# A change to a kernel

A Trainium2 kernel in raw Bass. Each change is traced through the code before it is run; then its result is given, and at the end why.

## The inputs

From the reference program:

~~~python
D_MODEL = 1024
BATCH = 1
SEQ = 2048
DEPTH = 2
DEC_BATCH = 8
DEC_SEQ = 8
PAST_LEN = 16384
PAGE_SIZE = 128
N_EVEN = (DEPTH + 1) // 2
N_ODD = DEPTH // 2
RET_HEADS = 4
RET_DK = 64
RET_DV = 128
RET_CHUNK = 64
RET_ROPE_BASE = 10000.0
RET_Q = RET_HEADS * RET_DK
RET_V = RET_HEADS * RET_DV
RWKV_HEADS = 8
RWKV_N = 64
RWKV_W = RWKV_HEADS * RWKV_N
RWKV_LORA_W = 64
RWKV_LORA_A = 64
RWKV_GN_EPS = 64e-5
SHIFT_W = 3 * RWKV_W + RWKV_LORA_W + RWKV_LORA_A
GDN_HEADS = 8
GDN_DK = 128
GDN_DV = 128
GDN_CONV = 4
GDN_CHUNK = 64
GDN_QK = GDN_HEADS * GDN_DK
GDN_VW = GDN_HEADS * GDN_DV
GDN_QKV = 2 * GDN_QK + GDN_VW
E_IN = 2 * RET_Q + 2 * RET_V + SHIFT_W + RWKV_W
E_MIX = RET_V + RWKV_W
O_IN = GDN_QKV + GDN_VW + 2 * GDN_HEADS
O_MIX = GDN_VW
NORM_EPS = 1e-6
L2_EPS = 1e-12
kernel_name = 'hybrid_retention_rwkv7_gdn_step'
~~~

The reference program's inputs, by name, type and shape:

~~~text
x_prompt: float32 [1, 2048, 1024]
x_sample: float32 [8, 8, 1024]
state_ret: float32 [1, 8, 4, 64, 128]
state_rwkv: float32 [1, 8, 8, 64, 64]
state_shift: float32 [1, 8, 1664]
state_gdn: float32 [1, 8, 8, 128, 128]
state_conv: float32 [1, 8, 3, 3072]
norm_e: float32 [1, 1024]
w_in_e: float32 [1, 1024, 3712]
rwkv_mu: float32 [1, 1664]
rwkv_w0: float32 [1, 512]
rwkv_w2: float32 [1, 64, 512]
rwkv_a0: float32 [1, 512]
rwkv_a2: float32 [1, 64, 512]
rwkv_kk: float32 [1, 512]
rwkv_ka: float32 [1, 512]
rwkv_rk: float32 [1, 8, 64]
rwkv_ln_w: float32 [1, 512]
rwkv_ln_b: float32 [1, 512]
ret_norm_w: float32 [1, 512]
w_out_e: float32 [1, 1024, 1024]
norm_o: float32 [1, 1024]
w_in_o: float32 [1, 1024, 4112]
gdn_conv_w: float32 [1, 4, 3072]
gdn_a_log: float32 [1, 8]
gdn_dt_bias: float32 [1, 8]
gdn_norm_w: float32 [1, 128]
w_out_o: float32 [1, 1024, 1024]
final_norm: float32 [1024]
~~~

## The kernel

This version passes the check below. Parts that the changes do not touch are left out, as marked.

~~~python
import concourse.bass as bass
import numpy as np
from concourse import mybir
from contextlib import ExitStack
F32 = mybir.dt.float32
F32R = mybir.dt.float32r
ALU = mybir.AluOpType
ACT = mybir.ActivationFunctionType
AXX = mybir.AxisListType.X
P = 128
D = 1024
KD = D // P
SEQ, DEC_B, DEC_T = 2048, 8, 8
NS = DEC_B * DEC_T
PT = SEQ // P
# ... lines 16 to 19 left out
RH, RDK, RDV = 4, 64, 128
WH, WN = 8, 64
# ... lines 22 to 24 left out
GH, GD = 8, 128
# ... lines 26 to 39 left out
NCH = 5
CHN = 424
# ... lines 42 to 45 left out
def project_phase(nc, name, x, norm_row, w_in, tok_cols, gated, ch_blocks, tok_out, ch_out, taps, mix):
# ... lines 47 to 49 left out
    UW = max(n for _, n in units)
    PARTS = 4
    HK = KD // PARTS
    EARLY, BUFS, RAW, SLOTS, STAGES, XB = 2, 2, 4, 6, 4, 3
# ... lines 54 to 57 left out
    with ctx:
        def sb(n, shape):
            return ctx.enter_context(nc.sbuf_tensor(f"{name}_{n}", shape, F32))
        def sem(n):
            return new_semaphore(nc, sems, f"{name}_{n}")
        xnT_hi = sb("xnT_hi", [P, KD, XT])
        xnT_lo = sb("xnT_lo", [P, KD, XT])
        w_hi = [sb(f"w_hi{j}", [P, KD, UW]) for j in range(BUFS)]
        w_lo = [sb(f"w_lo{j}", [P, KD, UW]) for j in range(BUFS)]
# ... lines 67 to 83 left out
        slot = [ctx.enter_context(nc.psum_tensor(f"{name}_ps{j}", [P, 512], F32)) for j in range(SLOTS)]
        turned = ctx.enter_context(nc.psum_tensor(f"{name}_turned", [P, KD, P], F32))
        flat = turned[:].rearrange("p k c -> p (k c)")
        tanh = [flat[:, j * 512:j * 512 + CHN] for j in range(2)]
        s_w = [sem(f"raw{j}_loaded") for j in range(RAW)]
        s_wh = sem("weights_rounded")
        s_ws = sem("weights_split")
# ... lines 91 to 110 left out
        def products():
            for t in range(NT):
                for u in range(EARLY):
                    yield u, ("tok", t)
            for u in range(EARLY, n_tok):
                for t in range(NT):
                    yield u, ("tok", t)
            for u in range(n_tok, n_units):
                for b in range(units[u][1] // P):
                    for c in range(NCH):
                        yield u, ("ch", b, c)
# ... lines 122 to 132 left out
        READ, counts = {}, [0, 0]
# ... lines 134 to 209 left out
        def _(act):
            def A(o, i, f, **kw):
                return nc.scalar.activation(o, i, f, **kw)
# ... lines 213 to 223 left out
            def round_weights(u):
                if u >= BUFS:
                    act.wait_ge(s_full, LAST_OF[u - BUFS] + 1)
                n = units[u][1]
                for i, r, ks in parts(u):
                    act.wait_ge(s_w[r % RAW], 16 * (r // RAW + 1))
                    A(w_hi[u % BUFS][:, ks, 0:n].bitcast(F32R), raw[r % RAW][:, :, 0:n], ACT.Copy).then_inc(s_wh, 1)
            def gate(n, u):
# ... lines 232 to 234 left out
                to, ps = stage[n % STAGES], slot[n % SLOTS]
# ... lines 236 to 292 left out
        def _(dve):
# ... lines 294 to 301 left out
            def split_x(t):
                at = slice(t * P, (t + 1) * P)
# ... lines 304 to 306 left out
            def split_weights(u):
                n = units[u][1]
                for i, r, ks in parts(u):
                    dve.wait_ge(s_wh, r + 1)
                    nc.vector.tensor_tensor(w_lo[u % BUFS][:, ks, 0:n].bitcast(F32R), raw[r % RAW][:, :, 0:n],
                                            w_hi[u % BUFS][:, ks, 0:n], ALU.subtract).then_inc(s_ws, 1)
            def gate(n, u):
                g = gate_cols(u)
                dve.wait_ge(s_gt, GATE[n])
                to = stage[n % STAGES][:, 0:g]
                stt(to, to, 1.0, slot[n % SLOTS][:, 0:g], ALU.add, ALU.mult).then_inc(s_ev[1], 1)
            def convolve(n, c):
                i = n - FIRST_CH
                b, to = i // NCH, stage[n % STAGES]
                dve.wait_ge(s_ev[0], READ[n][1])
                stage_free(dve, n)
                for tap in range(taps):
                    k = cw[:, tap, b:b + 1]
                    at = c * CHN + tap
# ... lines 326 to 337 left out
            def conv_silu(n, c):
                i = n - FIRST_CH
                to = stage[n % STAGES][:, 0:conv_width(c)]
# ... lines 341 to 374 left out
        def _(pe):
# ... lines 376 to 382 left out
            def product(n, u, what):
# ... lines 384 to 389 left out
                for i, (xs, ws) in enumerate(((xnT_hi, w_hi), (xnT_hi, w_lo), (xnT_lo, w_hi))):
                    for k in range(KD):
                        if what[0] == "tok":
                            left = xs[:, k, what[1] * P:(what[1] + 1) * P]
                            right = ws[u % BUFS][:, k, 0:units[u][1]]
                        else:
                            left = ws[u % BUFS][:, k, what[1] * P:(what[1] + 1) * P]
                            right = xs[:, k, what[2] * CHN:(what[2] + 1) * CHN]
# ... lines 398 to 407 left out
def bc(ap, n):
    shape = list(ap.shape)
    return ap.unsqueeze(len(shape)).to_broadcast(shape + [n])
def bc1(ap, n):
    shape = list(ap.shape)
    return ap.unsqueeze(1).to_broadcast([shape[0], n] + shape[1:])
# ... lines 414 to 427 left out
        for half in range(2):
# ... lines 429 to 434 left out
Q = 32
# ... lines 436 to 457 left out
    half = RDK // 2
# ... lines 459 to 467 left out
def mix_even_phase(nc, t_in, out):
    ctx = ExitStack()
    sems = []
    with ctx:
        def sb(n, shape):
            return ctx.enter_context(nc.sbuf_tensor(f"me_{n}", shape, F32))
        def sem(n):
            return new_semaphore(nc, sems, f"me_{n}")
        H = WH
# ... lines 477 to 481 left out
        w_out = sb("w_out", [P, KD, D])
# ... lines 483 to 488 left out
        seqs = sb("seqs", [P, DEC_B])
# ... lines 490 to 505 left out
        tokK = [sb(f"tokK{j}", [P, 4, P]) for j in range(2)]
        tokV = [sb(f"tokV{j}", [P, H, WN]) for j in range(2)]
# ... lines 508 to 512 left out
        IL = sb("IL", [P, H, P])
        ILc = sb("ILc", [P, H, Q])
        TA = sb("TA", [P, H, 2, Q])
        XA = sb("XA", [P, H, Q])
        TB = sb("TB", [P, H, 2 * Q])
        X64 = sb("X64", [P, H, 2 * Q])
        TF = sb("TF", [P, H, P])
# ... lines 520 to 534 left out
        osq = sb("osq", [P, RH, RDV])
# ... lines 536 to 538 left out
        mix = sb("mix", [P, D])
        mixT = sb("mixT", [P, KD, P])
        def flat(ap):
            return ap.rearrange("p a c -> p (a c)")
# ... lines 543 to 550 left out
        bk = [ctx.enter_context(nc.psum_tensor(f"me_b{j}", [P, 512], F32)) for j in range(8)]
        A_, B_, C_, D_, BX, BY, BC = bk[3], bk[4], bk[2], bk[6], bk[7], bk[1], (bk[0], bk[5])
        def heads(ap, b):
            return ap[:].rearrange("p (h c) -> p h c", c=b)
        s_c = sem("constants_loaded")
        s_w = sem("output_weights_loaded")
# ... lines 557 to 561 left out
        E = {n: sem(n) for n in (
            "lin_ready lora0_ready lora1_ready tanh_ready lw_ready decays_ready exps_ready kk_raw squares_ready k_ready bonus_in "
            "factors_ready factors_turned tok_written sums_ready lengths_ready keys0_ready keys1_ready low_read first_T "
            "rotated qk_turned qkT_written q_scaled scores0_ready scores1_ready att_written ret_ready o_copied "
            "ret_delta0_ready ret_delta1_ready ret_state_new "
            "mga0_ready mga1_ready mga_read mgb0_ready mgb1_ready mgb_read g20_ready g21_ready g2_read "
# ... lines 568 to 586 left out
        s_m = sem("values_by_sequence_ready")
# ... lines 588 to 595 left out
        def await_(eng, name, n):
            if n >= 0:
                eng.wait_ge(E[name], n + 1)
# ... lines 599 to 770 left out
            def A(o, i, f, **kw):
                return nc.scalar.activation(o, i, f, **kw)
# ... lines 773 to 898 left out
        def _(dve):
            def tt(o, a, b, op):
                return nc.vector.tensor_tensor(o, a, b, op)
# ... lines 902 to 905 left out
            M, AD, SU = ALU.mult, ALU.add, ALU.subtract
# ... lines 907 to 953 left out
            def low_products(m):
# ... lines 955 to 960 left out
                for k in range(4):
                    at = slice(k * Q, (k + 1) * Q)
# ... lines 963 to 998 left out
            def diagonals(n):
# ... lines 1000 to 1003 left out
                for k in range(4):
                    at = slice(k * Q, (k + 1) * Q)
# ... lines 1006 to 1012 left out
                    nc.vector.tensor_copy(TB[Q:2 * Q, :, 0:Q], BY[Q:2 * Q, 0:8 * Q].rearrange("p (h c) -> p h c", c=Q)).then_inc(E["low_written"], 1)
# ... lines 1014 to 1055 left out
            def mixed(t):
# ... lines 1057 to 1069 left out
            def new_ret_state(h):
                dve.wait_ge(s_mur, 2 * (h + 1))
                p0 = 64 * (h % 2)
                for c in range(2):
                    part = sre[h // 2][p0:p0 + 64, 4 * c:4 * c + 4, :]
# ... lines 1075 to 1168 left out
        def _(pe):
            def mm(o, l, r, start=True, stop=True):
                return nc.tensor.matmul(o, l, r, start=start, stop=stop)
# ... lines 1172 to 1240 left out
            def level_X(n, b):
# ... lines 1242 to 1251 left out
                for h in range(H):
                    if b < Q:
                        for k in range(4):
                            at = quarter(k)
                            last_op = mm(BX[at, h * Q:(h + 1) * Q], ILc[at, h, :], TA[at, h, 0, :])
                    elif b == Q:
                        for k in (0, 2):
                            at, to = quarter(k), quarter(k + 1)
# ... lines 1260 to 1263 left out
            def level_T(n, b):
                if level_count(n, b) is None:
                    return
                pe.wait_ge(s_pxc, level_count(n, b))
                pe.sem_inc(s_pass, 1)
                for h in range(H):
                    if b < Q:
                        for k in range(4):
                            at = quarter(k)
                            last_op = mm(BY[at, h * Q:(h + 1) * Q], TA[at, h, 1, :], XA[at, h, :])
                    elif b == Q:
                        cols = slice(h * Q, (h + 1) * Q)
                        mm(BY[quarter(1), cols], TA[quarter(1), h, 1, :], XA[quarter(1), h, :])
                        mm(BY[quarter(2), cols], XA[quarter(3), h, :], TA[quarter(3), h, 1, :])
                        last_op = mm(BY[quarter(0), cols], XA[quarter(1), h, :], TA[quarter(1), h, 1, :])
                    else:
                        last_op = mm(BY[0:2 * Q, h * 2 * Q:(h + 1) * 2 * Q], X64[2 * Q:P, h, :], TF[2 * Q:P, h, 2 * Q:P])
                last_op.then_inc(s_pt, 1)
# ... lines 1282 to 1384 left out
            def low_rank(q):
# ... lines 1386 to 1391 left out
                for b in range(4):
                    for k, bank in enumerate((BX, BY)):
                        at = slice(64 * k, 64 * k + 64)
# ... lines 1395 to 1419 left out
            def sample_ret_state(h):
# ... lines 1421 to 1426 left out
                for c in range(2):
                    mm(((BX, BY), (D_, B_))[h % 2][c][p0:p0 + 64, :], ks[:, h, :], vmr[h % 2][:, c * 512:(c + 1) * 512]).then_inc(s_mur, 1)
            def sample_wk_state(h):
                b, p0 = h // 2, 64 * (h % 2)
                bank = (A_, C_)[b % 2]
                pe.wait_ge(s_m, h + 1)
# ... lines 1433 to 1524 left out
def mix_odd_phase(nc, t_in, out):
    ctx = ExitStack()
    sems = []
    with ctx:
        def sb(n, shape):
            return ctx.enter_context(nc.sbuf_tensor(f"mo_{n}", shape, F32))
        def sem(n):
            return new_semaphore(nc, sems, f"mo_{n}")
# ... lines 1533 to 1539 stand in the diff
        ident = ident_sb[:]
        seqs = sb("seqs", [P, DEC_B])
        gw = sb("gw", [P, GD])
        fin = sb("fin", [P, D])
# ... lines 1544 to 1547 left out
        gseq = sb("gseq", [P, H, DEC_B])
        c2 = [sb(f"c{j}", [P, NQ, P]) for j in range(2)]
        sq = sb("sq", [P, 2 * H, P])
# ... lines 1551 to 1581 stand in the diff
        BA, BB, BC, BX, BY = (3, 4), (2, 6), (0, 5), 7, 1
        def heads(ap, b):
            return ap[:].rearrange("p (h c) -> p h c", c=b)
        def head(pair, h):
            return bk[pair[h // 4]][:, h % 4 * P:(h % 4 + 1) * P]
        ms, rs, fs = st[:, 0:H], st[:, H:2 * H], st[:, 2 * H:2 * H + 3]
        class Scales:
            def __init__(self, n):
                self.beta, self.g, self.egc, self.edl, self.egl = (gall[:, n, k, :] for k in range(5))
                j = n % 4
                self.ss = sc[j][:, 0:2, :].rearrange("p a h -> p (a h)")
# ... lines 1593 to 1608 stand in the diff
        s_pt = sem("T_ready")
        s_ptc = sem("T_written")
# ... lines 1611 to 1615 left out
        s_m = sem("values_by_sequence_ready")
# ... lines 1617 to 1625 left out
        def await_(eng, name, n):
            if n >= 0:
                eng.wait_ge(E[name], n + 1)
        def table_of(n):
# ... lines 1630 to 1635 stand in the diff
                b = dict(queries=0, keys=H, values=2 * H)[what]
                sp.dma_start(c2[n % 2][:, b:b + H, :],
                             t_in["ch_o"][:, b:b + H, FRONT + n * P:FRONT + (n + 1) * P]).then_inc(s_in[what][n % 2], 16)
            def load_z(n):
                sp.dma_start(z[n % 2][:], t_in["tok_o"][n * P:(n + 1) * P, 0:D]).then_inc(s_z[n % 2], 16)
            def load_h(n):
                sp.dma_start(h_sb[n % 2][:], t_in["h"][n * P:(n + 1) * P, :]).then_inc(s_h[n % 2], 16)
            def load_states(which):
                for h in which:
                    sp.dma_start(sg[h], t_in["gdn_s_in"][:, h]).then_inc(s_smp, 16)
            for dst, src in ((ba[:], t_in["tok_o"][:, D:D + 2 * H].rearrange("(n p) c -> p n c", p=P)),
                             (tabs["prompt"][:], t_in["tab_op"]), (tabs["sample"][:], t_in["tab_os"]), (alog[:], t_in["alog"]),
                             (seqs[:], t_in["seqs"]), (blocks[:], t_in["blocks"].rearrange("p (n c) -> p n c", c=Q)),
                             (ident, t_in["ident"]), (gw[:], t_in["gw"]), (fin[:], t_in["fin"])):
                sp.dma_start(dst, src).then_inc(s_c, 16)
# ... lines 1651 to 1661 stand in the diff
                    await_(sp, "u1_ready", t)
                    load_c(m, "queries")
                    await_(sp, "o_ready", t)
                    load_c(m, "values")
                if t == PT - 1:
# ... lines 1667 to 1677 stand in the diff
                    await_(sp, "mixed", t)
                    load_z(m)
                if o is not None:
                    await_(sp, "y_ready", o)
                    sp.dma_start(out["y"][o * P:(o + 1) * P, :], h_sb[o % 2][:]).then_inc(E["y_stored"], 16)
# ... lines 1683 to 1691 left out
        def _(pool):
            def mul(o, a, b):
                return nc.gpsimd.tensor_tensor(o, a, b, ALU.mult)
            def mask_g(m):
                await_(pool, "diff_ready", m - 1)
                mul(gm[:], bc1(table_of(m)[:, 2 * P:3 * P], H), bc(Scales(m).g, P)).then_inc(E["masked_g"], 1)
            def weigh_gates(t):
                pool.wait_ge(s_z[t % 2], 16 * (t // 2 + 1))
                g = z[t % 2][:].rearrange("p (h c) -> p h c", c=GD)
                mul(g, g, bc1(gw[:], H)).then_inc(E["gates_weighted"], 1)
            def mask_decays(m):
# ... lines 1703 to 1706 left out
                mul(EDs[:], ED[:], bc1(tab[:, 0:P], H))
                pool.drain()
                mul(ED[:], ED[:], bc1(tab[:, P:2 * P], H)).then_inc(E["decays_masked"], 1)
            def scale_values(m):
                await_(pool, "values_written", m)
# ... lines 1712 to 1719 stand in the diff
            pool.wait_ge(s_c, 16 * N_C)
            pool.wait_ge(s_pro, 7)
            for o, p, t, n, m in STEPS:
                if m is not None:
                    mask_g(m)
                if t is not None:
                    weigh_gates(t)
# ... lines 1727 to 1732 stand in the diff
                        mul(sg[h], sg[h], bc(gseq[:, h, :], GD)).then_inc(s_dec, 1)
        @block.scalar
        def _(act):
            def A(o, i, f, **kw):
# ... lines 1737 to 1756 stand in the diff
                    for p0 in (2 * Q, 0):
                        last_op = A(F[p0:p0 + Q, :, p0 + Q:p0 + 2 * Q],
                                    bk[BY][p0:p0 + Q, 0:8 * Q].rearrange("p (h c) -> p h c", c=Q), ACT.Copy)
                else:
                    last_op = A(F[0:2 * Q, :, 2 * Q:P], bk[BY][0:2 * Q, :].rearrange("p (h c) -> p h c", c=2 * Q), ACT.Copy)
                last_op.then_inc(s_ptc, 1)
            def square_queries(m):
                await_(act, "queries_turned", m)
                A(sq[:, 0:4, :], heads(bk[BB[0]], P), ACT.Square)
# ... lines 1766 to 1773 stand in the diff
                await_(act, "products1_read", m - 1)
                A(ED[:, 0:4, :], heads(bk[BB[0]], P), ACT.Exp)
                A(ED[:, 4:8, :], heads(bk[BB[1]], P), ACT.Exp).then_inc(E["decay_exp"], 1)
# ... lines 1777 to 1784 stand in the diff
            def values(m):
                await_(act, "values_turned", m)
                await_(act, "u1_ready", m - 2)
                A(tokV[m % 2][:, 0:4, :], heads(bk[BA[0]], P), ACT.Copy, scale=0.5)
                A(tokV[m % 2][:, 4:8, :], heads(bk[BA[1]], P), ACT.Copy, scale=0.5).then_inc(E["values_written"], 1)
            def head_roots(t):
                await_(act, "stats_ready", t)
                A(rs, ms, ACT.Sqrt).then_inc(E["rms_ready"], 1)
            def roots(m):
                await_(act, "sums_read", m)
# ... lines 1795 to 1801 stand in the diff
            act.wait_ge(s_pro, 1)
            A(gall[:, :, 0, :], ba[:, :, 0:H], ACT.Tanh, scale=0.5)
# ... lines 1804 to 1817 left out
            for o, p, t, n, m in STEPS:
# ... lines 1819 to 1842 left out
                if m is not None:
                    values(m)
# ... lines 1845 to 1850 stand in the diff
                return nc.vector.tensor_tensor(o, a, b, op)
            def ts(o, a, s1, s2, op0, op1):
# ... lines 1853 to 1855 left out
            M, AD, SU = ALU.mult, ALU.add, ALU.subtract
            def sample_products():
                for q in range(2):
                    dve.wait_ge(s_ks, q + 1)
                    nc.vector.memset(gmq[:, 4 * q:4 * q + 4, :, NS:P], 0.0)
                    nc.vector.tensor_copy(gmq[:, 4 * q:4 * q + 4, :, 0:NS], bk[BA[q]][:].rearrange("p (h w c) -> p h w c", h=4, w=2)).then_inc(s_ksc, 1)
            def right_side(t):
                v = tokV[t % 2]
                await_(dve, "values_scaled", t)
                for q in range(2):
                    await_(dve, f"ks{q}_ready", t)
                    for h in range(4 * q, 4 * q + 4):
                        last_op = stt(v[:, h, :], head(BA, h), Scales(t).negc[:, h:h + 1], v[:, h, :], M, AD)
                    last_op.then_inc(E[f"rhs{q}_ready"], 1)
# ... lines 1870 to 1887 stand in the diff
                await_(dve, "state_delta_ready", t)
                for h in range(H):
                    last_op = stt(S[:, h, :], S[:, h, :], Scales(t).egl[:, h:h + 1], head(BA, h), M, AD)
                last_op.then_inc(E["state_new"], 1)
            def mask(n, b):
# ... lines 1893 to 1896 left out
                if b < Q:
                    tt(XA[:], px, bc1(blocks[:, LEVELS.index(b), :], H), M).then_inc(s_pxc, 1)
                elif b == Q:
                    nc.vector.tensor_copy(XA[:], px).then_inc(s_pxc, 1)
                else:
                    nc.vector.tensor_copy(X64[2 * Q:P], bk[BX][2 * Q:P, :].rearrange("p (h c) -> p h c", c=2 * Q)).then_inc(s_pxc, 1)
            def turn_blocks(n, b):
                if level_count(n, b) is None:
                    return
                dve.wait_ge(s_ptc, level_count(n, b))
# ... lines 1907 to 1913 stand in the diff
                    if g < 2:
                        nc.vector.tensor_copy(TB[at, :, at], TA[at, :, 0, :])
                    last_op = nc.vector.tensor_copy(F[at, :, at], TA[at, :, 1, :])
                last_op.then_inc(E["diagonals_copied"], 1)
            def low_block(n):
                dve.wait_ge(s_pt, level_count(n, Q))
                nc.vector.tensor_copy(TB[Q:2 * Q, :, 0:Q], bk[BY][Q:2 * Q, 0:8 * Q].rearrange("p (h c) -> p h c", c=Q)).then_inc(E["low_written"], 1)
            def head_stats(t):
                rq = Scales(t).rq
                await_(dve, "o_squared", t)
# ... lines 1924 to 1926 left out
                dve.drain()
                tt(ms, ms, rq, M)
# ... lines 1929 to 1935 stand in the diff
                tt(ms, ms, Scales(t).rq, M)
                dve.drain()
                tt(o[:], o[:], bc(ms, GD), M)
                dve.drain()
                await_(dve, "gates_weighted", t)
                await_(dve, "mix_turned", t - 1)
                tt(mix[:], flat(o), z[t % 2][:], M).then_inc(E["mixed"], 1)
            def residual(p, q):
# ... lines 1944 to 1946 left out
                tt(hj, hj, bk[BC[q]][:], AD).then_inc(E["h_ready" if q else "h0_ready"], 1)
            def final_norm(p):
# ... lines 1949 to 1952 left out
                stt(hj[:], hj[:], fs[:, 2:3], fin[:], M, M).then_inc(E["y_ready"], 1)
            def lengths(m):
                s_ = Scales(m)
# ... lines 1956 to 1958 left out
                ts(s_.ss, s_.ss, 4 * L2_EPS, None, AD, ALU.bypass).then_inc(E["sums_read"], 1)
# ... lines 1960 to 1967 left out
            def query_lengths(m):
                s_ = Scales(m)
                await_(dve, "roots_ready", m)
                nc.vector.reciprocal(s_.rq, s_.root[:, 0:8]).then_inc(E["scales_ready"], 1)
                dve.drain()
# ... lines 1973 to 1979 stand in the diff
                await_(dve, "decays_masked", m)
                for q in range(2):
                    await_(dve, f"products{q}_ready", m)
                    for h in range(4 * q, 4 * q + 4):
# ... lines 1984 to 1989 stand in the diff
                        last_op = tt(AT[m % 2][:, at, :], two[:, :, 0, :], ED[:, at, :], M)
                    last_op.then_inc(E[f"products{q}_read"], 1)
                dve.drain()
                for g in range(4):
                    at = slice(g * Q, (g + 1) * Q)
                    tt(ILc[at], L[at, :, at], bc1(blocks[at, 5, :], H), AD)
                dve.drain()
                tt(TA[:, :, 1, :], ILc[:], bc1(blocks[:, 0, :], H), M)
                dve.drain()
                nc.vector.transpose(TA[:, :, 0, :], TA[:, :, 1, :]).then_inc(E["first_T"], 1)
# ... lines 2000 to 2006 stand in the diff
                for q in range(2):
                    part = sg[h][:, 4 * q:4 * q + 4, :]
                    last_op = tt(part, part, heads(bk[(BA, BB)[h % 2][q]], GD), AD)
# ... lines 2010 to 2037 left out
            for o, p, t, n, m in STEPS:
                if t == PT:
                    sample_products()
                if t is not None:
# ... lines 2042 to 2047 stand in the diff
                    turn_blocks(n, 2)
                    mask(n, 4)
# ... lines 2050 to 2093 left out
        def _(pe):
            def mm(o, l, r, start=True, stop=True):
                return nc.tensor.matmul(o, l, r, start=start, stop=stop)
            def turn(o, i):
                return nc.tensor.transpose(o, i, ident)
            def state_products(t):
# ... lines 2100 to 2102 left out
                if t == PT:
                    pe.wait_ge(s_smp, 16 * H)
                    await_(pe, "state_new", PT - 1)
                    await_(pe, "o_summed", PT - 1)
# ... lines 2107 to 2124 left out
            def solve(t):
                pe.wait_ge(s_ptc, LV[t + 1])
# ... lines 2127 to 2133 stand in the diff
                await_(pe, "w_ready", t)
                for h in range(H):
# ... lines 2136 to 2144 stand in the diff
                if h < 2:
                    await_(pe, "o_summed", PT)
# ... lines 2147 to 2154 left out
            def level_X(n, b):
                if level_count(n, b) is None:
                    return
                if b == LEVELS[1]:
                    await_(pe, "first_T", n)
                pe.wait_ge(s_ptc, level_count(n, b) - 1)
                if b == 2 * Q:
                    await_(pe, "diagonals_copied", n)
                    await_(pe, "low_written", n)
                pe.sem_inc(s_pass, 1)
                for h in range(H):
                    if b < Q:
                        for g in range(4):
                            at = quarter(g)
                            last_op = mm(bk[BX][at, h * Q:(h + 1) * Q], ILc[at, h, :], TA[at, h, 0, :])
# ... lines 2170 to 2183 stand in the diff
                    if b < Q:
                        for g in range(4):
                            at = quarter(g)
                            last_op = mm(bk[BY][at, h * Q:(h + 1) * Q], TA[at, h, 1, :], XA[at, h, :])
                    elif b == Q:
                        cols = slice(h * Q, (h + 1) * Q)
                        mm(bk[BY][quarter(1), cols], TA[quarter(1), h, 1, :], XA[quarter(1), h, :])
                        mm(bk[BY][quarter(2), cols], XA[quarter(3), h, :], TA[quarter(3), h, 1, :])
                        last_op = mm(bk[BY][quarter(0), cols], XA[quarter(1), h, :], TA[quarter(1), h, 1, :])
                    else:
                        last_op = mm(bk[BY][0:2 * Q, h * 2 * Q:(h + 1) * 2 * Q], X64[2 * Q:P, h, :], F[2 * Q:P, h, 2 * Q:P])
                last_op.then_inc(s_pt, 1)
            def turn_mix(p):
                await_(pe, "mixed", p)
                await_(pe, "h0_ready", p - 1)
                await_(pe, "h_ready", p - 1)
                for k in range(KD):
                    last_op = turn(head(BC, k), mix[:, k * P:(k + 1) * P])
                last_op.then_inc(E["mix_turned"], 1)
            def project(p, part):
# ... lines 2204 to 2212 stand in the diff
                await_(pe, "masked_g", m)
                await_(pe, "o_summed", m - 2)
# ... lines 2215 to 2218 left out
            def turn_keys(m):
# ... lines 2220 to 2224 left out
                last_op.then_inc(E["keys_turned"], 1)
            def turn_queries(m):
# ... lines 2227 to 2230 left out
                last_op.then_inc(E["queries_turned"], 1)
            def turn_values(m):
                pe.wait_ge(s_in["values"][m % 2], 16 * (m // 2 + 1))
                await_(pe, "keys_written", m)
                for h in range(H):
                    last_op = turn(head(BA, h), c2[m % 2][:, 16 + h, :])
                last_op.then_inc(E["values_turned"], 1)
            def products(m, q):
                c = c2[m % 2]
                await_(pe, "squares_ready" if q else "values_written", m)
                for h in range(4 * q, 4 * q + 4):
                    o = bk[(BA, BB)[q][h % 4 // 2]][:, h % 2 * 256:(h % 2 + 1) * 256]
                    last_op = mm(o, c[:, 8 + h, :], c[:, h:h + 9:8, :])
                last_op.then_inc(E[f"products{q}_ready"], 1)
# ... lines 2245 to 2255 left out
            for o, p, t, n, m in STEPS:
# ... lines 2257 to 2300 left out
                if n is not None:
                    level_T(n, 32)
                if m is not None:
# ... lines 2304 to 2318 stand in the diff
                        sample_state(h)
                        project(p, h)
    end_phase(nc, sems)
def build(nc, t_in, out):
    project_phase(nc, "pe", t_in["x"], t_in["norm_e"], t_in["w_in_e"], E_TOK, (D, 2 * D), NSH, t_in["tok_e"], t_in["ch_e"],
                  2, (t_in["mu"], t_in["shift_s_in"], out["shift_p"], out["shift_s"], False))
    mix_even_phase(nc, t_in, dict(out, h=t_in["h"]))
# ... lines 2326 to 2364 left out
SCRATCH = dict(tok_e=(COLS, E_TOK), ch_e=(P, NSH, FRONT + COLS), tok_o=(COLS, O_TOK), ch_o=(P, NQ, FRONT + COLS), h=(ROWS, D))
# ... lines 2366 to 2368 left out
def kernel(**inputs):
# ... lines 2370 to 2373 left out
    t_in = {k[3:]: nc.dram_tensor(k, v.shape, F32, kind="ExternalInput").ap() for k, v in arrays.items()}
    t_in.update({k: nc.dram_tensor(f"scratch_{k}", s, F32, kind="Internal").ap() for k, s in SCRATCH.items()})
# ... lines 2376 to 2392 left out
~~~

## The check

Each version is built for the chip and then run in the instruction-level simulator with its race detector on. The run must end, and the outputs must be finite and agree with the reference within bounds. A version can fail by a data race, a semaphore race, a deadlock, NaN or inf, wrong values, a read of memory that it has not written, or a refusal by the build. The simulator fills memory that was never written with NaN and refuses most reads of bytes that still belong to an earlier tile.

## Change 1, to the kernel above

~~~diff
--- before.py
+++ after.py
@@ -1533,7 +1533,8 @@
         H = GH
         z = [sb(f"z{j}", [P, D]) for j in range(2)]
         h_sb = [sb(f"h{j}", [P, D]) for j in range(2)]
-        w_out = sb("w_out", [P, KD, D])
+        w_hi = sb("w_hi", [P, KD, D])
+        w_lo = sb("w_lo", [P, KD, D])
         tabs = {"prompt": sb("tab_p", [P, 4 * P]), "sample": sb("tab_s", [P, 4 * P])}
         blocks = sb("blocks", [P, 6, Q])
         ident_sb = sb("ident", [P, P])
@@ -1551,31 +1552,33 @@
         sc = [sb(f"sc{j}", [P, 9, H]) for j in range(4)]
         tokK = [sb(f"tokK{j}", [P, H, GD]) for j in range(2)]
         tokV = [sb(f"tokV{j}", [P, H, GD]) for j in range(2)]
-        o1 = [sb(f"o1_{j}", [P, H, GD]) for j in range(2)]
+        o1 = sb("o1", [P, H, GD])
         st = sb("st", [P, 2 * H + 3])
         gm = sb("gm", [P, H, P])
         ED = sb("ED", [P, H, P])
         EDs = sb("EDs", [P, H, P])
         AT = [sb(f"AT{j}", [P, H, P]) for j in range(2)]
-        IL = [sb(f"IL{j}", [P, H, P]) for j in range(2)]
+        IL = sb("IL", [P, H, P])
         ILc = sb("ILc", [P, H, Q])
         TA = sb("TA", [P, H, 2, Q])
         XA = sb("XA", [P, H, Q])
         TB = sb("TB", [P, H, 2 * Q])
         X64 = sb("X64", [P, H, 2 * Q])
-        TF = [sb(f"TF{j}", [P, H, P]) for j in range(2)]
+        TF = sb("TF", [P, H, P])
         Wv = sb("Wv", [P, H, GD])
         Wd = sb("Wd", [P, H, GD])
         S = sb("S", [P, H, GD])
         mix = sb("mix", [P, D])
         mixT = sb("mixT", [P, KD, P])
+        mixT_lo = sb("mixT_lo", [P, KD, P])
         def flat(ap):
             return ap[:].rearrange("p h c -> p (h c)")
         def osq(t):
             return tokV[t % 2] if t == PT else Wd
         c1 = flat(c2[1])
-        pieces = [c1[:, k * D:(k + 1) * D] for k in range(3)] + [flat(a) for a in (EDs, IL[1], AT[1], tokK[1], tokV[1])]
+        pieces = [c1[:, k * D:(k + 1) * D] for k in range(3)] + [flat(a) for a in (EDs, Wd, AT[1], tokK[1], tokV[1])]
         sg = [a.rearrange("p (q v) -> p q v", q=DEC_B) for a in pieces]
+        raw_w = [flat(AT[1]), flat(Wv), flat(Wd), mix[:], flat(o1), h_sb[0][:], h_sb[1][:], z[1][:]]
         gmq = flat(sq).rearrange("p (h w c) -> p h w c", h=H, w=2)
         Xq = [gm[:], ED[:]]
         bk = [ctx.enter_context(nc.psum_tensor(f"mo_b{j}", [P, 512], F32)) for j in range(8)]
@@ -1593,16 +1596,18 @@
                 self.root = sc[j][:, 2:4, :].rearrange("p a h -> p (a h)")
                 self.rq, self.r2, self.bR2, self.nbR2, self.negc = (sc[j][:, k, :] for k in range(4, 9))
         s_c = sem("constants_loaded")
-        s_w = sem("output_weights_loaded")
+        s_w = [sem(f"output_weights{k}_loaded") for k in range(KD)]
+        s_wh = sem("output_weights_rounded")
+        s_ws = sem("output_weights_split")
         s_in = {what: [sem(f"{what}{j}_loaded") for j in range(2)] for what in ("queries", "keys", "values")}
         s_z = [sem(f"gates{j}_loaded") for j in range(2)]
         s_h = [sem(f"h{j}_loaded") for j in range(2)]
         s_pro = sem("prologue_step")
         E = {n: sem(n) for n in (
             "masked_g diff_ready decay_exp decays_masked squares_ready sums_read roots_ready scales_ready "
-            "keys_turned keys_written queries_turned values_turned values_written values_scaled gates_weighted ks0_ready ks1_ready rhs0_ready rhs1_ready "
+            "keys_turned keys_written queries_turned values_turned values_written values_scaled gates_weighted mixT_rounded ks0_ready ks1_ready rhs0_ready rhs1_ready "
             "qs_ready qs_scaled products0_ready products1_ready products0_read products1_read "
-            "first_T diagonals_copied low_written u0_ready u1_ready w_ready wd_ready o_ready o_summed o_squared stats_ready rms_ready "
+            "first_T diagonals_copied low_written u0_ready u1_ready w_ready o_ready o_summed o_squared stats_ready rms_ready "
             "state_delta_ready state_new mixed mix_turned mixT_written projected0 projected1 h0_ready h_ready h_squared y_ready y_stored").split()}
         s_px = sem("X_ready")
         s_pxc = sem("X_masked")
@@ -1630,6 +1635,7 @@
             return tabs["sample" if n == PT else "prompt"]
         STEPS = [tuple(j if 0 <= j < NT else None for j in (t - 2, t - 1, t, t + 1, t + 2)) for t in range(-2, NT + 2)]
         N_C = 9
+        WEIGHTS_AT = {(0, None): (0, 1, 2, 3), (1, None): (4, 5, 6, 7)}
         @block.sync
         def _(sp):
             def load_c(n, what):
@@ -1651,11 +1657,15 @@
             for n in range(2):
                 for what in ("keys", "queries", "values"):
                     load_c(n, what)
-            sp.dma_start(w_out[:], t_in["w_out_o"]).then_inc(s_w, 16)
-            for n in range(2):
-                load_z(n)
-                load_h(n)
+            for k in range(KD):
+                sp.dma_start(raw_w[k], t_in["w_out_o"][:, k, :]).then_inc(s_w[k], 16)
+            load_z(0)
             for o, p, t, n, m in STEPS:
+                if t == 0:
+                    sp.wait_ge(s_ws, KD)
+                    load_h(0)
+                    load_h(1)
+                    load_z(1)
                 if t is not None and m is not None:
                     await_(sp, "qs_ready", t)
                     load_c(m, "keys")
@@ -1667,11 +1677,13 @@
                     await_(sp, "products0_read", PT)
                     await_(sp, "products1_read", PT)
                     await_(sp, "qs_ready", t)
-                    load_states((0, 1, 2, 3, 4))
+                    load_states((0, 1, 2, 3))
                     await_(sp, "o_ready", t)
                     load_states((5,))
                     await_(sp, "state_delta_ready", t)
                     load_states((6, 7))
+                    await_(sp, "stats_ready", t)
+                    load_states((4,))
                     await_(sp, "state_new", t)
                     sp.dma_start(out["gdn_p"], S[:]).then_inc(s_so, 16)
                 if t is not None and m is not None:
@@ -1712,8 +1724,10 @@
                 await_(pool, "scales_ready", m)
                 v = tokV[m % 2]
                 mul(v[:], v[:], bc(Scales(m).root[:, 8:16], GD)).then_inc(E["values_scaled"], 1)
-            for j in range(2):
-                nc.gpsimd.memset(TF[j][:], 0.0)
+            def split_weights(k):
+                pool.wait_ge(s_wh, k + 1)
+                nc.gpsimd.tensor_tensor(w_lo[:, k, :].bitcast(F32R), raw_w[k], w_hi[:, k, :], ALU.subtract).then_inc(s_ws, 1)
+            nc.gpsimd.memset(TF[:], 0.0)
             nc.gpsimd.memset(TB[:], 0.0)
             nc.gpsimd.memset(eps[:], NORM_EPS)
             nc.gpsimd.memset(S[:], 0.0).then_inc(s_pro, 1)
@@ -1727,6 +1741,8 @@
                 if m is not None:
                     mask_decays(m)
                     scale_values(m)
+                for k in WEIGHTS_AT.get((m, t), ()):
+                    split_weights(k)
                 if t == PT:
                     for h in range(H):
                         pool.wait_ge(s_ks, h // 4 + 1)
@@ -1737,20 +1753,26 @@
                 return nc.scalar.activation(o, i, f, **kw)
             def scale_queries(t):
                 await_(act, "qs_ready", t)
-                await_(act, "mixed", t - 2)
+                await_(act, "mixed", t - 1)
+                if t == 0:
+                    act.wait_ge(s_ws, KD)
                 for h in range(H):
-                    last_op = A(o1[t % 2][:, h, :], head(BB, h), ACT.Copy, scale=Scales(t).egc[:, h:h + 1])
+                    last_op = A(o1[:, h, :], head(BB, h), ACT.Copy, scale=Scales(t).egc[:, h:h + 1])
                 last_op.then_inc(E["qs_scaled"], 1)
             def write_mixT(p):
                 await_(act, "mix_turned", p)
                 await_(act, "projected1", p - 1)
-                A(mixT[:, 0:4, :], heads(bk[BC[0]], P), ACT.Copy)
-                A(mixT[:, 4:8, :], heads(bk[BC[1]], P), ACT.Copy).then_inc(E["mixT_written"], 1)
+                for half in range(2):
+                    last_op = A(mixT[:, 4 * half:4 * half + 4, :].bitcast(F32R), heads(bk[BC[half]], P), ACT.Copy)
+                last_op.then_inc(E["mixT_rounded"], 1)
+            def round_weights(k):
+                act.wait_ge(s_w[k], 16)
+                A(w_hi[:, k, :].bitcast(F32R), raw_w[k], ACT.Copy).then_inc(s_wh, 1)
             def level(n, b):
                 if level_count(n, b) is None:
                     return
                 act.wait_ge(s_pt, level_count(n, b))
-                F = TF[n % 2]
+                F = TF
                 if b < Q:
                     last_op = A(TA[:, :, 0, :], bk[BY][:, 0:8 * Q].rearrange("p (h c) -> p h c", c=Q), ACT.Copy)
                 elif b == Q:
@@ -1766,8 +1788,9 @@
                 A(sq[:, 4:8, :], heads(bk[BB[1]], P), ACT.Square).then_inc(E["squares_ready"], 1)
             def square_outputs(t):
                 await_(act, "o_summed", t)
-                await_(act, "state_delta_ready" if t < PT else "u1_ready", t)
-                A(osq(t)[:], o1[t % 2][:], ACT.Square).then_inc(E["o_squared"], 1)
+                await_(act, "stats_ready", t - 1)
+                await_(act, "u1_ready", t)
+                A(osq(t)[:], o1[:], ACT.Square).then_inc(E["o_squared"], 1)
             def decays(m):
                 await_(act, "diff_ready", m)
                 await_(act, "products0_read", m - 1)
@@ -1777,8 +1800,8 @@
             def keys(m):
                 await_(act, "keys_turned", m)
                 await_(act, "state_delta_ready", m - 2)
-                A(tokK[m % 2][:, 0:4, :], heads(bk[BA[0]], P), ACT.Copy)
-                A(tokK[m % 2][:, 4:8, :], heads(bk[BA[1]], P), ACT.Copy)
+                for h in range(H):
+                    A(tokK[m % 2][:, h, :], head(BA, h), ACT.Copy, scale=Scales(m).edl[:, h:h + 1])
                 await_(act, "sums_read", m - 1)
                 A(sq[:, 8:12, :], heads(bk[BA[0]], P), ACT.Square)
                 A(sq[:, 12:16, :], heads(bk[BA[1]], P), ACT.Square).then_inc(E["keys_written"], 1)
@@ -1795,7 +1818,7 @@
                 A(Scales(m).root, Scales(m).ss, ACT.Sqrt).then_inc(E["roots_ready"], 1)
             def final_root(p):
                 await_(act, "h_ready", p)
-                A(flat(mixT), h_sb[p % 2][:], ACT.Square, accum_out=fs[:, 0:1])
+                A(flat(mixT).bitcast(F32R), h_sb[p % 2][:], ACT.Square, accum_out=fs[:, 0:1])
                 act.drain()
                 A(fs[:, 1:2], fs[:, 0:1], ACT.Sqrt, scale=1.0 / D, bias=eps[:]).then_inc(E["h_squared"], 1)
             act.wait_ge(s_c, 16 * N_C)
@@ -1845,6 +1868,8 @@
                     roots(m)
                 if n is not None:
                     level(n, 64)
+                for k in WEIGHTS_AT.get((m, t), ()):
+                    round_weights(k)
         @block.vector
         def _(dve):
             def tt(o, a, b, op):
@@ -1870,18 +1895,24 @@
             def solved(t):
                 s_ = Scales(t)
                 await_(dve, "o_ready", t - 1)
+                await_(dve, "state_delta_ready", t - 1)
+                if t == 0:
+                    dve.wait_ge(s_ws, KD)
                 for q in range(2):
                     await_(dve, f"u{q}_ready", t)
                     last_op = tt(Wv[:, 4 * q:4 * q + 4, :], heads(bk[BA[q]], GD), bc(s_.bR2[:, 4 * q:4 * q + 4], GD), M)
                 last_op.then_inc(E["w_ready"], 1)
-                dve.drain()
-                await_(dve, "state_delta_ready", t - 1)
-                tt(Wd[:], Wv[:], bc(s_.edl, GD), M).then_inc(E["wd_ready"], 1)
+            def split_mix(p):
+                await_(dve, "mixT_rounded", p)
+                for half in range(2):
+                    part = slice(4 * half, 4 * half + 4)
+                    last_op = tt(mixT_lo[:, part, :].bitcast(F32R), heads(bk[BC[half]], P), mixT[:, part, :], SU)
+                last_op.then_inc(E["mixT_written"], 1)
             def outputs(t):
                 await_(dve, "o_ready", t)
                 await_(dve, "qs_scaled", t)
                 for q in range(2):
-                    o = o1[t % 2][:, 4 * q:4 * q + 4, :]
+                    o = o1[:, 4 * q:4 * q + 4, :]
                     last_op = tt(o, o, heads(bk[BB[q]], GD), AD)
                 last_op.then_inc(E["o_summed"], 1)
             def new_state(t):
@@ -1907,7 +1938,7 @@
                 nc.vector.transpose(TA[:, :, 1, :], TA[:, :, 0, :])
                 dve.drain()
             def diagonals(n):
-                F = TF[n % 2]
+                F = TF
                 await_(dve, "u1_ready", n - 2)
                 for g in range(4):
                     at = slice(g * Q, (g + 1) * Q)
@@ -1929,7 +1960,7 @@
                 dve.drain()
                 ts(ms, ms, 1.0 / GD, NORM_EPS, M, AD).then_inc(E["stats_ready"], 1)
             def mixed(t):
-                o = o1[t % 2]
+                o = o1
                 await_(dve, "rms_ready", t)
                 nc.vector.reciprocal(ms, rs)
                 dve.drain()
@@ -1973,7 +2004,7 @@
                 ts(s_.rq, s_.rq, GD ** -0.5, None, M, ALU.bypass)
             def products(m):
                 s_ = Scales(m)
-                L = IL[m % 2]
+                L = IL
                 def pair(h):
                     a = bk[(BA, BB)[h // 4][h % 4 // 2]][:].rearrange("p (h w c) -> p h w c", h=2, w=2)
                     return a[:, h % 2]
@@ -1984,6 +2015,8 @@
                         stt(L[:, h, :], pair(h)[:, 1, :], s_.nbR2[:, h:h + 1], EDs[:, h, :], M, M)
                     if q == 0:
                         await_(dve, "o_ready", m - 2)
+                    if m == 1:
+                        dve.wait_ge(s_ws, 1)
                     for k in range(2):
                         at = slice(4 * q + 2 * k, 4 * q + 2 * k + 2)
                         two = bk[(BA, BB)[q][k]][:].rearrange("p (h w c) -> p h w c", h=2, w=2)
@@ -2000,7 +2033,7 @@
             def by_sequence(h):
                 if h >= 2:
                     dve.wait_ge(s_mu, h - 1)
-                tt(Xq[h % 2], bc1(Wd[:, h, :], DEC_B), bc(seqs[:], GD), M).then_inc(s_m, 1)
+                tt(Xq[h % 2], bc1(Wv[:, h, :], DEC_B), bc(seqs[:], GD), M).then_inc(s_m, 1)
             def sample_state(h):
                 dve.wait_ge(s_dec, h + 1)
                 dve.wait_ge(s_mu, h + 1)
@@ -2042,6 +2075,8 @@
                     right_side(t)
                 if n is not None:
                     mask(n, 2)
+                if p is not None:
+                    split_mix(p)
                 if t is not None:
                     solved(t)
                 if n is not None:
@@ -2127,7 +2162,7 @@
                 for q in range(2):
                     await_(pe, f"rhs{q}_ready", t)
                     for h in range(4 * q, 4 * q + 4):
-                        last_op = mm(head(BA, h), TF[t % 2][:, h, :], tokV[t % 2][:, h, :])
+                        last_op = mm(head(BA, h), TF[:, h, :], tokV[t % 2][:, h, :])
                     last_op.then_inc(E[f"u{q}_ready"], 1)
             def attend(t):
                 await_(pe, "qs_scaled", t)
@@ -2136,9 +2171,8 @@
                     last_op = mm(head(BB, h), AT[t % 2][:, h, :], Wv[:, h, :])
                 last_op.then_inc(E["o_ready"], 1)
             def state_delta(t):
-                await_(pe, "wd_ready", t)
                 for h in range(H):
-                    last_op = mm(head(BA, h), tokK[t % 2][:, h, :], Wd[:, h, :])
+                    last_op = mm(head(BA, h), tokK[t % 2][:, h, :], Wv[:, h, :])
                 last_op.then_inc(E["state_delta_ready"], 1)
             def sample_state(h):
                 pe.wait_ge(s_m, h + 1)
@@ -2170,14 +2204,14 @@
                     elif b == Q:
                         for g in (0, 2):
                             at, to = quarter(g), quarter(g + 1)
-                            last_op = mm(bk[BX][to, h * Q:(h + 1) * Q], IL[n % 2][at, h, to], TA[at, h, 0, :])
+                            last_op = mm(bk[BX][to, h * Q:(h + 1) * Q], IL[at, h, to], TA[at, h, 0, :])
                     else:
-                        last_op = mm(bk[BX][2 * Q:P, h * 2 * Q:(h + 1) * 2 * Q], IL[n % 2][0:2 * Q, h, 2 * Q:P], TB[0:2 * Q, h, :])
+                        last_op = mm(bk[BX][2 * Q:P, h * 2 * Q:(h + 1) * 2 * Q], IL[0:2 * Q, h, 2 * Q:P], TB[0:2 * Q, h, :])
                 last_op.then_inc(s_px, 1)
             def level_T(n, b):
                 if level_count(n, b) is None:
                     return
-                F = TF[n % 2]
+                F = TF
                 pe.wait_ge(s_pxc, level_count(n, b))
                 pe.sem_inc(s_pass, 1)
                 for h in range(H):
@@ -2204,9 +2238,11 @@
                 q, first = part // 4, part % 4 * 2
                 if part == 0:
                     await_(pe, "mixT_written", p)
-                    pe.wait_ge(s_w, 16)
+                    pe.wait_ge(s_ws, KD)
                 for k in range(first, first + 2):
-                    last_op = mm(bk[BC[q]][:], mixT[:, k, :], w_out[:, k, q * 512:(q + 1) * 512], start=(k == 0), stop=(k == KD - 1))
+                    for i, (left, right) in enumerate(((mixT, w_hi), (mixT, w_lo), (mixT_lo, w_hi))):
+                        last_op = mm(bk[BC[q]][:], left[:, k, :].bitcast(F32R), right[:, k, q * 512:(q + 1) * 512].bitcast(F32R),
+                                     start=(k == 0 and i == 0), stop=(k == KD - 1 and i == 2))
                 if part % 4 == 3:
                     last_op.then_inc(E[f"projected{q}"], 1)
             def decay_sums(m):
@@ -2304,15 +2340,14 @@
                     turn_values(m)
                 if n is not None:
                     level_X(n, 64)
+                if m is not None:
+                    products(m, 0)
+                if n is not None:
+                    level_T(n, 64)
+                if m is not None:
+                    products(m, 1)
                 if p is not None and p < PT:
                     project(p, 6)
-                if m is not None:
-                    products(m, 0)
-                if n is not None:
-                    level_T(n, 64)
-                if m is not None:
-                    products(m, 1)
-                if p is not None and p < PT:
                     project(p, 7)
                 if p == PT:
                     for h in range(H):
~~~

### Trace

1. The diff, in order:
- `w_out` becomes `w_hi` and `w_lo`. `o1`, `IL` and `TF` go from two buffers to one, and `mixT_lo` is new.
- `pieces[4]` becomes `Wd`. `raw_w` aliases eight 4 KiB buffers.
- `s_w` becomes eight semaphores. `s_wh`, `s_ws` and `mixT_rounded` are new, and `wd_ready` goes.
- SP stages weights by k and delays `load_h(0)`, `load_h(1)` and `load_z(1)`. State 4 is loaded later.
- Pool splits weights. ACT rounds weights and mixT, and scales `tokK` by `edl`.
- DVE gains `split_mix`. `solved` loses the `Wd` product, and `by_sequence` reads `Wv`.
- PE uses single `TF`/`IL`, three F32R products per k, and a later `project(p, 6)`.

2. Space in bytes per partition.
- z and h 16384, w_hi and w_lo 65536, tabs 4096, blocks 768, ident 512, seqs 32, gw 512, fin 4096: 91936.
- `gall` (17*5*8*4 = 2720), `ba` (1088), `alog` and `eps` (about 68) stand in omitted lines and are sized from their uses: 95812.
- gseq 256, c2 24576, sq 8192, sc 1152: 129988.
- tokK and tokV 16384, o1 4096, st 76, gm, ED and EDs 12288, AT 8192: 171024.
- IL 4096, ILc 1024, TA 2048, XA 1024, TB 2048, X64 2048, TF 4096: 187408.
- Wv, Wd, S 12288, then mix, mixT, mixT_lo 12288: 211984.
The Trainium skill's SBUF page gives about 208 KiB usable, 212992, so about 1 KiB is free. This is narrow, and the omitted declarations are a small risk.

3. Who overwrites the `raw_w` aliases? `STEPS[0]` has m=0, t=None and `STEPS[1]` has m=1, n=0, t=None, so k=0..3 and then k=4..7 are processed before t=0.
- k=0 is `AT[1]`, first written by `products(1)`. `if m == 1: dve.wait_ge(s_ws, 1)` precedes that write. The increment comes from the Pool read of k=0, which itself waited for ACT's `s_wh` 1.
- k=1 is `Wv`: `solved(0)` waits `s_ws` 8.
- k=4 is `o1`: `scale_queries(0)` waits 8.
- k=2 is `Wd`: `square_outputs(0)` needs `o_summed` 0, hence `qs_scaled` 0, hence 8.
- k=3 is `mix`: `mixed(0)` needs `rms_ready` 0, later still.
- k=5,6,7 are `h_sb[0]`, `h_sb[1]` and `z[1]`: SP waits 8 before these loads.
All eight have a wait.

4. Can that SP wait block the weights it waits for? The chunk loads for tiles 0 and 1, all eight weight DMAs and `load_z(0)` are issued before it. Pool at m=1 needs `masked_g`, `decay_exp` and `scales_ready`, all from tiles 0 and 1. Its first `weigh_gates` is at t=0, after `split_weights(7)`. ACT rounds at the end of each of the two steps. DVE's wait for `s_ws` 1 at m=1 needs only m=0 work. No cycle shows.

5. Single `IL`: `products(m)` on DVE writes while n = m-1 uses it. PE issues `level_X(n, 64)`, the last `IL` reader, before `products(m, 0)`. The Trainium skill's tensor engine page states that matmuls complete in program order, so DVE's wait for `products0_ready` m covers that read. `level_X` for tile m falls in the next step.

6. Single `TF`: `diagonals(n)` keeps only `u1_ready` n-2, while `solve(n-1)` reads the same buffer in this step. Is that too weak? At n=1, t=0 the stated wait is absent. But DVE first runs `solved(0)`, which awaits `u0_ready` and `u1_ready` 0, and then `turn_blocks(1, 2)` and `mask(1, 4)`. The diagonals need the later levels, so they come after. Those increments sit on the last `TF` reads.
ACT's `level(n, 32)` waits for PE's T product, which needs DVE's masks after `solved(t)`. Zero areas stay zero, because each tile writes the same blocks. For the sample tile, `low_block` uses `level_count(n, Q)` without a None test, so level 32 is expected there. The old `TF[0]` also held tile 14's blocks.

7. Single `o1`: ACT `scale_queries(t)` awaits `mixed` t-1, whose increment follows the last read of `o`. `mixed(t-1)` needs `mix_turned` t-2, from PE's preceding step. That wait reaches back to the preceding step, so it makes no loop.

8. `Wd` as `osq`: `square_outputs(t)` awaits `stats_ready` t-1, after the reduction that read it. For t=16 the target is `tokV[0]`, with `u1_ready` 16 awaited. State 4 enters `Wd` after `stats_ready` 15, and `by_sequence` no longer reads `Wd`. The total on `s_smp` stays 8 × 16 = 128.

9. State update: `tokK` now carries `edl` per token, and the delta is (edl·K)ᵀ·Wv, equal to Kᵀ·(edl·Wv). The sample path changes both factors alike. `tokK` reuse awaits `state_delta_ready` m-2. `Wv` is guarded by both `o_ready` and `state_delta_ready` t-1. PE needs no `wd_ready`, since `attend(t)` awaited `w_ready` before.
Is `edl` written before `keys(0)` reads it? Its writer is in omitted prologue lines. Pool waits `s_pro` 7 before `masked_g`, and PE's `decay_sums` awaits `masked_g`. If `turn_keys` follows that, as the definitions suggest, the order holds. The call lines are not printed.
`by_sequence` on DVE reads `Wv` after the removed drain. `outputs(PT)` awaits `o_ready`, which follows `w_ready`, and that orders it if it comes first; the call is not printed.

10. `split_mix(p)`: in0 is PSUM bank 0 or 5, in1 is SBUF `mixT`, so only one PSUM input. ACT's reads of those banks end at `mixT_rounded`. PE overwrites them only after `mixT_written`, now DVE's increment. `mixT_lo` reuse is covered through ACT's wait for `projected1` p-1.
Can it deadlock ahead of `solved(t)`? It would if PE issued `turn_mix(p)` after `attend(t)`. That call line is not printed. `turn_mix(p)` needs only `mixed` p and `h_ready` p-1, both from the preceding step. This remains the main scheduling doubt.

11. F32R operands: `mixT`, `mixT_lo`, `w_hi` and `w_lo` are each written through `.bitcast(F32R)`, `final_root` included. Pool's subtraction has SBUF operands only, as Pool requires. Each product group starts at k=0,i=0 and stops at k=7,i=2, 512 columns in one bank. The dropped lo·lo term is small, the same scheme as `project_phase`.

12. The moved `project(p, 6)` awaits nothing new and uses bank 5, while `products` uses banks 2, 3, 4 and 6. `projected1` still comes at part 7, for all p.

13. Weighing: no printed line gives a race, a stale read or an illegal operand. The riskiest new access is `diagonals(n)` into the single `TF`, closed by `await_(dve, f"u{q}_ready", t)` in `solved`. The leftover risks are the roughly 1 KiB of space and the unseen places of `turn_mix` and `write_mixT`. The forecast is that the version passes.

Verdict before the run: it passes the check (chance of passing: 77 in 100).

### Result

The version passed the check. It also gave the right result on a Trainium2 chip.

## Why change 1 passed

A near version failed with a data race:

~~~text
RaceCondition: Single-core race (core 0)
WRITE(mo_o1) without proper synchronization with prior op READ(mo_o1) which is Pool instruction #470, but this WRITE is only synchronized with Pool instructions through #468.
Prior Instruction I-30463 :  PL TensorTensor wait:S[mo_output_weights_rounded]>=5 out=[dt.float32r@mo_w_lo_set+4096:[[8192, 128], [1, 1024]]] in=[dt.float32@mo_o1_set:[[1024, 128], [1, 1024]], dt.float32@mo_w_hi_set+4096:[[8192, 128], [1, 1024]]] op=AluOpType.subtract  update:S[mo_output_weights_split]++1
[cut]
~~~

From that version to this one:

~~~diff
--- before.py
+++ after.py
@@ -1755,4 +1755,6 @@
                 await_(act, "qs_ready", t)
                 await_(act, "mixed", t - 1)
+                if t == 0:
+                    act.wait_ge(s_ws, KD)
                 for h in range(H):
                     last_op = A(o1[:, h, :], head(BB, h), ACT.Copy, scale=Scales(t).egc[:, h:h + 1])
@@ -2014,4 +2016,6 @@
                     if q == 0:
                         await_(dve, "o_ready", m - 2)
+                    if m == 1:
+                        dve.wait_ge(s_ws, 1)
                     for k in range(2):
                         at = slice(4 * q + 2 * k, 4 * q + 2 * k + 2)
~~~

The change lends eight work buffers to the raw output weights, so the first ordinary write to each must follow Pool's `split_weights` read of it. The easiest place to break is `raw_w[4]`, which is `flat(o1)`: ACT's `scale_queries(0)` writes `o1`, and at t=0 both `await_(act, "mixed", t - 1)` and any earlier-tile wait are empty. `if t == 0: act.wait_ge(s_ws, KD)` closes it, because Pool increments `s_ws` once per split and `KD` is 8.

The near version lacks that wait. Its message names the prior read: Pool #470, waiting for `output_weights_rounded` >= 5, reading `mo_o1` and writing `mo_w_lo` at element 4096 = 4 × 1024, which is k=4. The write was ordered only through Pool #468. The message does not print the writer; it is likely `scale_queries(0)`, since `outputs` awaits `qs_scaled` first.

The second differing hunk adds a wait for `raw_w[0]`, `AT[1]`: `if m == 1: dve.wait_ge(s_ws, 1)` precedes the write of `AT[1]` by `products(1)`. A version missing only that wait was not run. The deciding rule, that a write must be ordered after another engine's last read of the same bytes, comes from the message; the Trainium skill's architecture page likewise says that engines synchronize only through semaphores. The passing run on the chip agrees.

The trace in hindsight. The forecast was right. Step 3 decided it: it matched all eight aliases to waits, including `AT[1]` and `o1`, the place that the near version left open.

Step 4 is false in "Pool at m=1 needs `masked_g`": Pool's own `mask_g` increments it, and the printed wait is on `diff_ready`. Step 10 is false in "needs only `mixed` p and `h_ready` p-1": `turn_mix` also awaits `h0_ready` p-1. Neither changes the verdict.

The sum 211984 recounts correctly, leaving about 1,000 bytes below about 208 KiB. The result settles the doubts about space and about deadlock around `turn_mix`. Steps 2, 6, 9 and 10 leaned partly on left-out lines: declarations, the sample levels, and call places.

To carry over. When working buffers are lent as one-time staging space, list for each alias the first ordinary write after it and check that the writing engine waits for the staging reader's semaphore count, above all in first trips where waits on earlier tiles are skipped.
